# A change to a kernel

A Trainium2 kernel in Tile. Each change is traced through the code before it is run; then its result is given, and at the end why.

## The inputs

From the reference program:

~~~python
D_MODEL = 1024
BATCH = 1
SEQ = 512
DEPTH = 2
GRID_W = 64
CTX_LEN = 256
MIX_W = D_MODEL
FN_W = MIX_W // 4
FN_GROUPS = 4
FN_GD = FN_W // FN_GROUPS
NA_HD = 64
NA_W = 3 * MIX_W // 8
NA_HEADS = NA_W // NA_HD
NA_KH = 8
NA_KW = 16
GLA_HEADS = 4
GLA_V_W = MIX_W - FN_W - NA_W
GLA_DV = GLA_V_W // GLA_HEADS
GLA_QK_W = GLA_V_W // 2
GLA_DK = GLA_QK_W // GLA_HEADS
GLA_RANK = 16
GLA_GATE_NORM = 16.0
GLA_CHUNK = 64
ROPE_BASE = 10000.0
D_FF = ((8 * D_MODEL // 3 + 255) // 256) * 256
N_IN = FN_W + 3 * NA_W + 2 * GLA_QK_W + 2 * GLA_V_W + 2 * GLA_RANK
EPS = 1e-6
kernel_name = "hybrid_fnet_natten_gla_prefix_block"
F32 = jnp.float32
_drawn_inputs = setup_inputs
def setup_inputs(seed: int = 0) -> dict:
    key = jax.random.key(seed)
    ks = jax.random.split(key, 20)
    nrm = lambda k, shape, s: jax.random.normal(k, shape, F32) * s
    return {
        "x": nrm(ks[0], (BATCH, SEQ, D_MODEL), 1.0),
        "c": nrm(ks[1], (BATCH, D_MODEL), 1.0),
        "ctx": nrm(ks[2], (BATCH, CTX_LEN, D_MODEL), 1.0),
        "c_ctx": nrm(ks[3], (D_MODEL,), 1.0),
        "ada_w": nrm(ks[4], (DEPTH, D_MODEL, 6 * D_MODEL), 0.5 * D_MODEL ** -0.5),
        "ada_b": nrm(ks[5], (DEPTH, 6 * D_MODEL), 0.01),
        "norm_mix": 1.0 + nrm(ks[6], (DEPTH, D_MODEL), 0.02),
        "norm_ffn": 1.0 + nrm(ks[7], (DEPTH, D_MODEL), 0.02),
        "w_in": nrm(ks[8], (DEPTH, D_MODEL, N_IN), D_MODEL ** -0.5),
        "fnet_w": nrm(ks[9], (DEPTH, FN_W, FN_W), FN_W ** -0.5),
        "na_q_norm": 1.0 + nrm(ks[10], (DEPTH, NA_HD), 0.02),
        "na_k_norm": 1.0 + nrm(ks[11], (DEPTH, NA_HD), 0.02),
        "na_rpb": nrm(ks[12], (DEPTH, NA_HEADS, 2 * NA_KH - 1, 2 * NA_KW - 1), 0.1),
        "gla_alpha_w": nrm(ks[13], (DEPTH, 2, GLA_RANK, GLA_QK_W), GLA_RANK ** -0.5),
        "gla_alpha_b": nrm(ks[14], (DEPTH, 2, GLA_QK_W), 0.1),
        "gla_o_norm": 1.0 + nrm(ks[15], (DEPTH, GLA_DV), 0.02),
        "w_out": nrm(ks[16], (DEPTH, MIX_W, D_MODEL), MIX_W ** -0.5),
        "ffn_w1": nrm(ks[17], (DEPTH, D_MODEL, D_FF), D_MODEL ** -0.5),
        "ffn_w3": nrm(ks[18], (DEPTH, D_MODEL, D_FF), D_MODEL ** -0.5),
        "ffn_w2": nrm(ks[19], (DEPTH, D_FF, D_MODEL), D_FF ** -0.5),
    }
def setup_inputs(seed=0):
    import zlib
    import numpy as np
    out = dict(_drawn_inputs(seed))
    spreads = {}
    factors = {'ada_b': 3.68,
     'norm_mix': 7.434,
     'norm_ffn': 6.552,
     'na_q_norm': 8.0,
     'na_k_norm': 8.0,
     'na_rpb': 8.0,
     'gla_alpha_b': 7.155,
     'gla_o_norm': 8.0}
    for name, (base, spread) in spreads.items():
        noise = np.random.default_rng([zlib.crc32(name.encode()), seed]).standard_normal(out[name].shape)
        drawn = base * np.exp(spread * noise) if base else spread * noise
        out[name] = __import__('jax').numpy.asarray(drawn.astype(out[name].dtype))
    for name, factor in factors.items():
        out[name] = (out[name] * factor).astype(out[name].dtype)
    return out
~~~

## The kernel

This version passes the check below.

~~~python
from contextlib import ExitStack
import numpy as np
import concourse.bacc as bacc
import concourse.bass as bass
import concourse.tile as tile
from concourse import mybir
from concourse.bass_utils import run_bass_kernel_spmd
F32 = mybir.dt.float32
F32R = mybir.dt.float32r
U32 = mybir.dt.uint32
AF = mybir.ActivationFunctionType
ALU = mybir.AluOpType
AX = mybir.AxisListType.X
PSUM = bass.MemoryType.PSUM
DM = 1024
KD = 8
TL, TC = 512, 256
DEPTH = 2
NFF = 22
EPS = 1e-6
NEG = -1e30
FF_PARTS = ((0, 8), (8, 15), (15, 22))
def _consts():
    f = np.float32
    c = {}
    c["ident"] = np.eye(128, dtype=f)
    s = np.arange(128)[:, None]
    t = np.arange(128)[None, :]
    same = (s // 64) == (t // 64)
    c["tri"] = np.stack([same & (s <= t), same & (s > t), same & (s >= t), same & (s < t)], 1).astype(f)
    c["msk"] = np.stack([same & (t >= s), same & (t <= s)], 1).astype(f)
    c["ind"] = (np.arange(128)[:, None] // 64 == np.arange(2)[None, :]).astype(f)
    pos = np.arange(TL)
    inv = 10000.0 ** (-np.arange(12) / 12.0)
    cs = np.zeros((TL, 2, 2, 24))
    for half, p in enumerate((pos // 64, pos % 64)):
        ang = (p[:, None].astype(f) * inv.astype(f)[None, :]).astype(np.float64)
        cs[:, 0, half, :12] = np.cos(ang)
        cs[:, 0, half, 12:] = np.cos(ang)
        cs[:, 1, half, :12] = -np.sin(ang)
        cs[:, 1, half, 12:] = np.sin(ang)
    c["rope"] = cs.reshape(4, 128, 2, 48).transpose(1, 0, 2, 3).astype(f)
    i = np.arange(64)
    th = 2 * np.pi * ((i[:, None] * i[None, :]) % 64) / 64
    d64 = np.zeros((2, 128, 128))
    for b in range(2):
        sl = slice(64 * b, 64 * b + 64)
        d64[0, sl, sl] = np.cos(th) / 8.0
        d64[1, sl, sl] = -np.sin(th) / 8.0
    c["d64"] = d64.transpose(1, 0, 2).astype(f)
    for nm, L in (("dftl", TL), ("dftc", TC)):
        i = np.arange(L)
        th = 2 * np.pi * ((i[:, None] * i[None, :]) % L) / L
        m = np.stack([np.cos(th), np.sin(th)]) / np.sqrt(L)
        c[nm] = m.reshape(2, L // 256, 2, 128, L).transpose(0, 1, 3, 2, 4).astype(f)
    return c
def _rpb_index():
    out = np.full((2, 128, 256), -1, np.int64)
    for q in range(128):
        for k in range(256):
            blk, r2, ck = k // 128, (k % 128) // 16, k % 16
            r, cq = q // 16, 8 + q % 16
            kc = 16 * blk + ck
            if cq - 8 <= kc < cq + 8:
                out[0, q, k] = (r2 - r + 7) * 31 + (kc - cq + 15)
            piece, r, c8 = q // 64, (q % 64) // 8, q % 8
            if blk == piece:
                cq = c8 if piece == 0 else 56 + c8
                kc = ck if piece == 0 else 48 + ck
                dc = min(max(kc - cq, -15), 15)
                out[1, q, k] = (r2 - r + 7) * 31 + dc + 15
    return out
def _layout(inp):
    a = {k: np.asarray(v) for k, v in inp.items()}
    f = np.float32
    h = dict(_consts())
    kp = lambda w: w.reshape(KD, 128, -1).transpose(1, 0, 2)
    h["xt"] = kp(a["x"][0].T)
    h["cxt"] = kp(a["ctx"][0].T)
    h["cc"] = kp(np.stack([a["c"][0], a["c_ctx"]], 1))
    w = a["ada_w"].reshape(DEPTH, KD, 128, 3, 2048)
    h["adaw"] = w.transpose(0, 3, 1, 2, 4)
    h["adab"] = a["ada_b"].reshape(DEPTH, 48, 128).transpose(0, 2, 1)
    h["nmix"] = a["norm_mix"].reshape(DEPTH, KD, 128).transpose(0, 2, 1)
    h["nffn"] = a["norm_ffn"].reshape(DEPTH, KD, 128).transpose(0, 2, 1)
    w = a["w_in"]
    pts = np.cumsum([256, 384, 384, 384, 192, 192, 384, 384, 32])
    fx, nq, nk, nv, gq, gk, gv, gg, ga = np.split(w, pts[:-1], axis=2)
    tm = lambda z: z.reshape(DEPTH, 4, 2, 128, -1).transpose(0, 1, 3, 2, 4)
    h["wfx"] = tm(fx)
    h["wg0"] = tm(np.concatenate([gq, gk, ga], 2))
    h["wg"] = np.stack([tm(z) for z in (gv, gg, nk, nv, nq)], 1)
    h["fnw"] = a["fnet_w"].reshape(DEPTH, 2, 128, 256).transpose(0, 2, 1, 3)
    g = np.stack([a["na_q_norm"], a["na_k_norm"]], 2)
    h["nag"] = np.concatenate([g, g], 1)
    rp = np.concatenate([a["na_rpb"].reshape(DEPTH, 6, 465), np.full((DEPTH, 6, 1), NEG, f)], 2)
    h["rpb"] = rp[:, :, _rpb_index()].transpose(0, 1, 3, 2, 4)
    al = np.zeros((DEPTH, 33, 2, 192), f)
    al[:, 0:16, 0] = a["gla_alpha_w"][:, 0]
    al[:, 16:32, 1] = a["gla_alpha_w"][:, 1]
    al[:, 32] = a["gla_alpha_b"]
    h["alpha"] = al.reshape(DEPTH, 33, 384)
    h["ogain"] = np.tile(a["gla_o_norm"], (1, 4)).reshape(DEPTH, 1, 384)
    w = a["w_out"].reshape(DEPTH, KD, 128, 4, 256)
    h["woa"] = w[:, [5, 6, 7, 0, 1]].transpose(0, 3, 2, 1, 4)
    h["wob"] = w[:, 2:5].transpose(0, 3, 2, 1, 4)
    w = np.stack([a["ffn_w1"], a["ffn_w3"]], 1).reshape(DEPTH, 2, KD, 128, NFF, 128)
    h["w13"] = w.transpose(0, 4, 3, 1, 2, 5)
    w = a["ffn_w2"].reshape(DEPTH, NFF, 128, 4, 2, 128).transpose(0, 3, 2, 4, 1, 5)
    for i, (p, q) in enumerate(FF_PARTS):
        h[f"w2{i}"] = w[:, :, :, :, p:q]
    return {k: np.ascontiguousarray(v, dtype=f) for k, v in h.items()}
def hybrid_kernel(tc, d, out, dbg=None):
    nc = tc.nc
    ctx = ExitStack()
    V, S, G, T = nc.vector, nc.scalar, nc.gpsimd, nc.tensor
    def pool(stack, name, side=None, bufs=1, space=None):
        kw = {"space": space} if space is not None else {}
        if side:
            kw["side"] = side
        return stack.enter_context(tc.tile_pool(name=name, bufs=bufs, reuse_waits="tile", **kw))
    uid = [0]
    def mk(p, shape, dt=F32, tag=None, bufs=None):
        uid[0] += 1
        kw = {}
        if bufs:
            kw["bufs"] = bufs
        return p.tile(shape, dt, tag=tag or f"u{uid[0]}", name=f"{tag or 'u'}_{uid[0]}", **kw)
    def dump(name, ap):
        if dbg and name in dbg:
            nc.sync.dma_start(out=dbg[name], in_=ap)
    psp = pool(ctx, "psum", space=PSUM)
    PA = lambda: mk(psp, [128, 512], F32, "a", 3)
    PB = lambda: mk(psp, [128, 512], F32, "b", 3)
    PM = lambda: mk(psp, [128, 512], F32, "m", 2)
    turn = [0]
    def dense(kinds):
        turn[0] += 1
        return {"a": PA, "b": PB, "m": PM}[kinds[turn[0] % len(kinds)]]()
    def mm(o, l, r, start, stop):
        T.matmul(o, lhsT=l, rhs=r, start=start, stop=stop, skip_group_check=True)
    def mm3(o, lh, ll, rh, rl, start, stop):
        mm(o, lh, rh, start, False)
        mm(o, ll, rh, False, False)
        mm(o, lh, rl, False, stop)
    def tt(e, o, a, b, op):
        e.tensor_tensor(out=o, in0=a, in1=b, op=op)
    def stt(o, a, s, b, op0, op1):
        V.scalar_tensor_tensor(out=o, in0=a, scalar=s, in1=b, op0=op0, op1=op1)
    def act(o, i, f=AF.Identity, **kw):
        S.activation(out=o, in_=i, func=f, **kw)
    def split(src, h, l):
        act(h, src, AF.Copy)
        tt(V, l, src, h.bitcast(F32), ALU.subtract)
    cp = pool(ctx, "const", "left")
    def const(name, shape, dt=F32):
        t = mk(cp, shape, dt)
        nc.sync.dma_start(out=t, in_=d[name])
        return t
    c32 = mk(cp, [128, KD, 32])
    G.memset(c32, 0.0)
    cin = mk(cp, [128, KD, 2])
    nc.sync.dma_start(out=cin, in_=d["cc"])
    cth = mk(cp, [128, KD, 2])
    act(cth, cin, AF.Tanh, scale=0.5)
    cu = mk(cp, [128, KD, 2])
    stt(cu, cth, 1.0, cin, ALU.add, ALU.mult)
    V.tensor_scalar(out=c32[:, :, 0:2], in0=cu, scalar1=0.5, scalar2=None, op0=ALU.mult)
    ident = const("ident", [128, 128])
    ones = mk(cp, [128, 128])
    V.memset(ones, 1.0)
    mhalf = mk(cp, [128, 8])
    V.memset(mhalf, -0.5)
    def open_x(l, srcl, srcc):
        st_ = ExitStack()
        xp = pool(st_, f"x{l}", "left")
        xl = [mk(xp, [128, TL]) for _ in range(KD)]
        xc = [mk(xp, [128, TC]) for _ in range(KD)] if srcc is not None else None
        for k in range(KD):
            if xc:
                nc.scalar.dma_start(out=xc[k], in_=srcc[:, k])
            nc.scalar.dma_start(out=xl[k], in_=srcl[:, k])
        return st_, xl, xc
    xst, xl, xc = open_x("in", d["xt"], d["cxt"])
    modT = [mk(cp, [128, 2, 48]) for _ in range(DEPTH)]
    smod = [mk(cp, [128, 2, 2, KD]) for _ in range(DEPTH)]
    def ada(l, q, rawp, bufs, PS):
        ps = PS()
        for k in range(KD):
            w = mk(rawp, [128, 4, 512], F32, "adaw", bufs)
            nc.sync.dma_start(out=w, in_=d["adaw"][l, q, k])
            for j in range(4):
                mm(ps[32 * j:32 * j + 32, :], c32[:, k, :], w[:, j, :], k == 0, k == KD - 1)
        sb = mk(rawp, [128, 512], F32, "adas", 1)
        act(sb, ps, AF.Copy)
        tp = PS()
        for i in range(4):
            T.transpose(tp[:, 128 * i:128 * i + 128], sb[:, 128 * i:128 * i + 128], ident)
        v = tp.rearrange("p (i j s) -> p s i j", i=4, j=4)
        for s in range(2):
            tt(V, modT[l][:, s, 16 * q:16 * q + 16].rearrange("p (j i) -> p i j", i=4), v[:, s],
               adab[l][:, 16 * q:16 * q + 16].rearrange("p (j i) -> p i j", i=4), ALU.add)
            if q == 0:
                stt(smod[l][:, s, 0], modT[l][:, s, 8:16], 1.0, nmix[l], ALU.add, ALU.mult)
            if q == 2:
                stt(smod[l][:, s, 1], modT[l][:, s, 32:40], 1.0, nffn[l], ALU.add, ALU.mult)
    adab, nmix, nffn = [], [], []
    for l in range(DEPTH):
        for lst, nm, n in ((adab, "adab", 48), (nmix, "nmix", KD), (nffn, "nffn", KD)):
            t = mk(cp, [128, n])
            nc.sync.dma_start(out=t, in_=d[nm][l])
            lst.append(t)
    drp = pool(ctx, "scratch", space=bass.MemoryType.DRAM)
    def norm_mod(xs, n, sc, sh, hs, tp):
        big = lambda tag, bufs: mk(tp, [128, TL], F32, tag, bufs)[:, :n]
        acc = big("nacc", 1)
        act(acc, xs[0], AF.Square)
        for k in range(1, KD):
            sq = big("nsq", 2)
            act(sq, xs[k], AF.Square)
            tt(V, acc, acc, sq, ALU.add)
        nt = n // 128
        sp = PA()
        for t in range(nt):
            mm(sp[:, t:t + 1], acc[:, 128 * t:128 * t + 128], ones[:, 0:1], t == 0, True)
        ms = mk(tp, [128, 4], F32, "nms", 2)
        V.tensor_scalar(out=ms[:, :nt], in0=sp[:, :nt], scalar1=1.0 / DM, scalar2=EPS, op0=ALU.mult, op1=ALU.add)
        rs = mk(tp, [128, 4], F32, "nrs", 2)
        tt(G, rs[:, :nt], ms[:, :nt], mhalf[:, :nt], ALU.pow)
        dg = big("ndg", 1).rearrange("p (a b) -> p a b", b=128)
        tt(V, dg, ident[:, None, :].to_broadcast([128, nt, 128]), rs[:, :nt, None].to_broadcast([128, nt, 128]),
           ALU.mult)
        rb = PA()
        mm(rb[:, :n], ones, dg.rearrange("p a b -> p (a b)"), True, True)
        for k in range(KD):
            t_ = big("nt", 2)
            stt(t_, xs[k], sc[:, k:k + 1], rb[:, :n], ALU.mult, ALU.mult)
            act(hs[k][:, 0], t_, AF.Identity, bias=sh[:, k:k + 1])
            stt(hs[k][:, 1], t_, sh[:, k:k + 1], hs[k][:, 0].bitcast(F32), ALU.add, ALU.subtract)
    def wload(p, src, shape, rb=2, hb=2, cap=None):
        n = int(np.prod(shape))
        cap = cap or n
        r = mk(p, [128, cap], F32, "raw", rb)[:, :n]
        nc.sync.dma_start(out=r, in_=src)
        hh = mk(p, [128, cap], F32R, "wh", hb)[:, :n]
        ll = mk(p, [128, cap], F32R, "wl", hb)[:, :n]
        split(r, hh, ll)
        pat = {2: "p (a b) -> p a b", 3: "p (a b c) -> p a b c"}[len(shape)]
        kw = dict(zip("abc", shape))
        return hh.rearrange(pat, **kw), ll.rearrange(pat, **kw)
    tri = const("tri", [128, 4, 128])
    msk = const("msk", [128, 2, 128])
    ind = const("ind", [128, 2])
    rope = const("rope", [128, 4, 2, 48])
    d64 = const("d64", [128, 2, 128])
    def lconst(nm, l, shape):
        t = mk(cp, shape, F32, "l_" + nm, 1)
        src = d[nm][l]
        nc.sync.dma_start(out=t, in_=src.to_broadcast(shape) if nm == "ogain" else src)
        return t
    for l in range(DEPTH):
        last = l == DEPTH - 1
        ctx_q = not last
        tiles = [0, 1, 2, 3, 4, 5]
        qtiles = tiles if ctx_q else tiles[2:]
        scr = {n: mk(drp, [TL + TC, 384], F32, f"scr_{n}{l}") for n in "kvqg"}
        p1 = ExitStack()
        hp = pool(p1, f"h{l}", "right")
        wp = pool(p1, f"w{l}", "right")
        hl = [mk(hp, [128, 2, TL], F32R) for _ in range(KD)]
        hc = [mk(hp, [128, 2, TC], F32R) for _ in range(KD)]
        nst_ = ExitStack()
        np0 = pool(nst_, f"n{l}", "left")
        if l == 0:
            ada(0, 0, np0, 4, PA)
        norm_mod(xc, TC, smod[l][:, 1, 0], modT[l][:, 1, 0:8], hc, np0)
        norm_mod(xl, TL, smod[l][:, 0, 0], modT[l][:, 0, 0:8], hl, np0)
        nst_.close()
        xst.close()
        alpha = lconst("alpha", l, [33, 384])
        nag = lconst("nag", l, [128, 2])
        qg = mk(cp, [128, 1], F32, "qg", 1)
        stt(qg, nag[:, 0:1], 0.125, nag[:, 1:2], ALU.mult, ALU.mult)
        ogb = lconst("ogain", l, [128, 384])
        fnw = lconst("fnw", l, [128, 2, 256])
        tp = pool(p1, f"t{l}", "right")
        zst, gst, s1 = ExitStack(), ExitStack(), ExitStack()
        zp = pool(zst, f"z{l}", "left")
        gp = pool(gst, f"gla{l}", "left")
        s1p = pool(s1, f"gs{l}", "left")
        def ht(k, part, i):
            if i < 2:
                return hc[k][:, part, 128 * i:128 * i + 128]
            return hl[k][:, part, 128 * i - 256:128 * i - 128]
        def wgroup(src, cols):
            return [wload(wp, src[i], (2, cols), 2, 5, 832) for i in range(4)]
        def group(src, cols, specs, evac):
            w = wgroup(src, cols)
            for i, c0 in specs:
                ps = dense("mb")[:, :cols - c0]
                for k in range(KD):
                    wh, wl = w[k // 2]
                    mm3(ps, ht(k, 0, i), ht(k, 1, i), wh[:, k % 2, c0:], wl[:, k % 2, c0:], k == 0, k == KD - 1)
                evac(i, ps)
        gqk = {}
        gv = {i: mk(gp, [128, 384], F32, f"gv{i}") for i in tiles}
        aT = mk(gp, [33, 768])
        V.memset(aT[32:33, :], 1.0)
        def ev_qk(i, ps):
            gqk[i] = mk(gp, [128, 8, 48], F32, "gqk", 6)
            ga = mk(tp, [128, 32], F32, "ga", 2)
            if i >= 2:
                raw = mk(tp, [128, 8, 48], F32, "raw_qk", 1)
                act(raw.rearrange("p a b -> p (a b)"), ps[:, :384], AF.Copy)
                act(ga, ps[:, 384:416], AF.Copy)
                t = i - 2
                t1 = mk(tp, [128, 8, 48], F32, "rp1", 1)
                t2 = mk(tp, [128, 8, 48], F32, "rp2", 1)
                cb = rope[:, t, 0][:, None, :].to_broadcast([128, 8, 48])
                tt(G, t1, raw, cb, ALU.mult)
                r4 = raw.rearrange("p a (h u w) -> p a h u w", h=2, u=2)
                o4 = t2.rearrange("p a (h u w) -> p a h u w", h=2, u=2)
                s4 = rope[:, t, 1].rearrange("p (h u w) -> p h u w", h=2, u=2)
                for u in range(2):
                    tt(G, o4[:, :, :, u], r4[:, :, :, 1 - u],
                       s4[:, None, :, u].to_broadcast([128, 8, 2, 12]), ALU.mult)
                tt(G, gqk[i], t1, t2, ALU.add)
            else:
                c0 = 0 if ctx_q else 192
                act(gqk[i].rearrange("p a b -> p (a b)")[:, c0:], ps[:, 0:384 - c0], AF.Copy)
                act(ga, ps[:, 384 - c0:416 - c0], AF.Copy)
            tps = PA()
            T.transpose(tps[:32, 0:128], ga, ident)
            act(aT[0:32, 128 * i:128 * i + 128], tps[:32, 0:128], AF.Copy)
        both = [(i, 0) for i in tiles]
        qonly = [(i, 0) for i in qtiles]
        group(d["wg0"][l], 416, [(i, 0 if i in qtiles else 192) for i in tiles], ev_qk)
        group(d["wg"][l, 0], 384, both, lambda i, ps: act(gv[i], ps, AF.Copy))
        npad = 2
        kend = [mk(s1p, [128, 8, 64]) for _ in range(npad)]
        glp = [mk(s1p, [128, 8, 64]) for _ in range(npad)]
        qin = {i: mk(gp, [128, 8, 64]) for i in qtiles}
        kin = {i: mk(gp, [128, 8, 64]) for i in qtiles}
        for t in kend + glp + list(qin.values()) + list(kin.values()):
            G.memset(t[:, :, 48:64], 0.0)
        st = {c: mk(gp, [128, 4, 96]) for c in range(12)}
        dec = mk(gp, [128, 6, 4, 2])
        v3 = lambda a: a.rearrange("p (a b) -> p a b", b=48)
        v4 = lambda a: a.rearrange("p (s a b) -> p s a b", s=2, a=4)
        p4 = lambda a: a[:, :, 0:48].rearrange("p (s a) b -> p s a b", s=2)
        for n, i in enumerate(tiles):
            zps = PA()[:, :384]
            mm(zps, aT[:, 128 * i:128 * i + 128], alpha, True, True)
            ab = mk(s1p, [128, 384], F32, "ab", 2)
            act(ab, zps, AF.Abs)
            act(ab, ab, AF.Exp, scale=-1.0)
            act(ab, ab, AF.Ln, bias=1.0)
            gl = glp[n % npad]
            stt(gl[:, :, 0:48], v3(zps), 0.0, v3(ab), ALU.min, ALU.subtract)
            dps = PA()
            for dp in range(4):
                mm(dps[:, 2 * dp:2 * dp + 2], gl[:, 2 * dp:2 * dp + 2, :].rearrange("p a b -> p (a b)"), ind,
                   dp == 0, True)
            act(dec[:, i].rearrange("p a b -> p (a b)"), dps[:, 0:8], AF.Exp, scale=1.0 / 16)
            bs = PA()[:, :384]
            for dr in range(2):
                mm(v3(bs)[:, 4 * dr:4 * dr + 4], tri[:, 2 * dr + 1], gl[:, 4 * dr:4 * dr + 4, 0:48], dr == 0, True)
            ee = mk(s1p, [128, 384], F32, "ee", 1)
            act(ee, bs, AF.Exp, scale=1.0 / 16)
            kb = gqk[i][:, 4:8][:, None].to_broadcast([128, 2, 4, 48])
            ke = kend[n % npad]
            tt(V, p4(ke), kb, v4(ee), ALU.mult)
            if i in qtiles:
                bi = PA()[:, :384]
                for dr in range(2):
                    mm(v3(bi)[:, 4 * dr:4 * dr + 4], tri[:, 2 * dr], gl[:, 4 * dr:4 * dr + 4, 0:48], dr == 0, True)
                eb = mk(s1p, [128, 384], F32, "eb", 1)
                act(eb, bi, AF.Exp, scale=1.0 / 16)
                en = mk(s1p, [128, 384], F32, "en", 1)
                act(en, bi, AF.Exp, scale=-1.0 / 16)
                qb = gqk[i][:, 0:4][:, None].to_broadcast([128, 2, 4, 48])
                tt(V, p4(qin[i]), qb, v4(eb), ALU.mult)
                tt(V, p4(kin[i]), kb, v4(en), ALU.mult)
            for ch in range(2):
                rows = slice(64 * ch, 64 * ch + 64)
                kv = PA()[:, :384]
                for dp in range(4):
                    for hh in range(2):
                        h = 2 * (dp % 2) + hh
                        mm(kv[64 * hh:64 * hh + 64, 96 * dp:96 * dp + 96], ke[rows, 2 * dp + hh],
                           gv[i][rows, 96 * h:96 * h + 96], dp == 0, True)
                act(st[2 * i + ch].rearrange("p a b -> p (a b)"), kv, AF.Copy)
        order = [list(range(12)), [3, 2, 1, 0] + list(range(11, 3, -1))]
        for n in range(1, 12):
            for dr in range(2):
                c, pr = order[dr][n], order[dr][n - 1]
                for pa in range(2):
                    dp = 2 * dr + pa
                    stt(st[c][:, dp], st[pr][:, dp], dec[:, c // 2, dp, c % 2:c % 2 + 1], st[c][:, dp],
                        ALU.mult, ALU.add)
        prev = [{order[dr][n]: order[dr][n - 1] for n in range(1, 12)} for dr in range(2)]
        def headnorm(dst, ps):
            sq = mk(tp, [128, 384], F32, "hsq", 1)
            act(sq, ps, AF.Square)
            ss = mk(tp, [128, 6], F32, "hss", 2)
            V.tensor_reduce(out=ss, in_=sq.rearrange("p (h e) -> p h e", h=6), op=ALU.add, axis=AX)
            V.tensor_scalar(out=ss, in0=ss, scalar1=1.0 / 64, scalar2=EPS, op0=ALU.mult, op1=ALU.add)
            rs = mk(tp, [128, 6], F32, "hrs", 2)
            tt(G, rs, ss, mhalf[:, :6], ALU.pow)
            tt(V, dst.rearrange("p (h e) -> p h e", h=6), ps.rearrange("p (h e) -> p h e", h=6),
               rs[:, :, None].to_broadcast([128, 6, 64]), ALU.mult)
        def ev_scr(nm):
            def ev(i, ps):
                dst = mk(tp, [128, 384], F32, "nst", 2)
                if nm in "kq":
                    headnorm(dst, ps)
                elif nm == "v":
                    act(dst, ps, AF.Copy)
                else:
                    th = mk(tp, [128, 384], F32, "gth", 1)
                    act(th, ps, AF.Tanh, scale=0.5)
                    stt(th, th, 1.0, ps, ALU.add, ALU.mult)
                    tt(G, dst, th, ogb, ALU.mult)
                nc.sync.dma_start(out=scr[nm][128 * i:128 * i + 128], in_=dst)
            return ev
        group(d["wg"][l, 1], 384, qonly, ev_scr("g"))
        group(d["wg"][l, 2], 384, both, ev_scr("k"))
        group(d["wg"][l, 3], 384, both, ev_scr("v"))
        group(d["wg"][l, 4], 384, qonly, ev_scr("q"))
        zl = [mk(zp, [128, 2, TL], F32R) for _ in range(2)]
        zc = [mk(zp, [128, 2, TC], F32R) for _ in range(2)] if ctx_q else None
        w = wgroup(d["wfx"][l], 256)
        for m in range(2):
            sl = slice(128 * m, 128 * m + 128)
            for (hs, n, z) in ((hc, TC, zc), (hl, TL, zl)):
                if z is None:
                    continue
                ps = dense("mb")[:, :n]
                for k in range(KD):
                    wh, wl = w[k // 2]
                    mm3(ps, wh[:, k % 2, sl], wl[:, k % 2, sl], hs[k][:, 0], hs[k][:, 1], k == 0, k == KD - 1)
                split(ps, z[m][:, 0], z[m][:, 1])
        p1.close()
        s1.close()
        if l == 0:
            dump("gv2", gv[2])
        yst = ExitStack()
        yp = pool(yst, f"y{l}", "right")
        ygl = [mk(yp, [128, 2, 3, 128], F32R) for _ in range(4)]
        ygc = [mk(yp, [128, 2, 3, 128], F32R) for _ in range(2)] if ctx_q else None
        yfl = [mk(yp, [128, 2, TL], F32R) for _ in range(2)]
        yfc = [mk(yp, [128, 2, TC], F32R) for _ in range(2)] if ctx_q else None
        s2 = ExitStack()
        s2p = pool(s2, f"gt{l}", "left")
        fst = ExitStack()
        fp = pool(fst, f"f{l}", "right")
        attm = [mk(s2p, [128, 2, 2, 128]) for _ in range(2)]
        attb = [mk(s2p, [128, 2, 2, 128]) for _ in range(2)]
        for t in attm + attb:
            G.memset(t, 0.0)
        for n, i in enumerate(qtiles):
            gu = mk(s2p, [128, 384], F32, "gu", 2)
            nc.sync.dma_start(out=gu, in_=scr["g"][128 * i:128 * i + 128])
            kT = mk(s2p, [128, 4, 128], F32, "kT", 2)
            qT = mk(s2p, [128, 4, 128], F32, "qT", 2)
            for src, dst, sc in ((kin[i], kT, 1.0), (qin[i], qT, 48.0 ** -0.5)):
                ps = PB()
                for dp in range(4):
                    T.transpose(ps[:, 128 * dp:128 * dp + 128], src[:, 2 * dp:2 * dp + 2].rearrange("p a b -> p (a b)"),
                                ident)
                act(dst.rearrange("p a b -> p (a b)"), ps, AF.Copy, scale=sc)
            am = [attm[n % 2], attb[n % 2]]
            for hh in range(2):
                r = slice(64 * hh, 64 * hh + 64)
                at = PA()
                for dp in range(4):
                    mm(at[:, 128 * dp:128 * dp + 128], kT[r, dp], qT[r, dp], dp == 0, True)
                for dr in range(2):
                    V.copy_predicated(am[dr][:, hh], msk[:, dr].bitcast(U32)[:, None].to_broadcast([128, 2, 128]),
                                      at[:, 256 * dr:256 * dr + 256].rearrange("p (a b) -> p a b", a=2))
            asum = mk(s2p, [128, 2, 2, 128], F32, "asum", 2)
            tt(G, asum, am[0], am[1], ALU.add)
            sq = mk(s2p, [128, 384], F32, "osq", 1)
            oo = []
            for hh in range(2):
                r = slice(64 * hh, 64 * hh + 64)
                o = PB()[:, :192]
                oo.append(o)
                for pa in range(2):
                    h = 2 * pa + hh
                    mm(o[:, 96 * pa:96 * pa + 96], asum[:, hh, pa], gv[i][:, 96 * h:96 * h + 96], pa == 0, False)
                for dr in range(2):
                    for pa in range(2):
                        dp = 2 * dr + pa
                        for ch in range(2):
                            c = 2 * i + ch
                            if c in prev[dr]:
                                mm(o[64 * ch:64 * ch + 64, 96 * pa:96 * pa + 96], qT[r, dp, 64 * ch:64 * ch + 64],
                                   st[prev[dr][c]][r, dp], False, dr == 1)
                act(sq[:, 192 * hh:192 * hh + 192], o, AF.Square)
            ss = mk(s2p, [128, 4], F32, "oss", 2)
            V.tensor_reduce(out=ss, in_=sq.rearrange("p (h e) -> p h e", h=4), op=ALU.add, axis=AX)
            V.tensor_scalar(out=ss, in0=ss, scalar1=4.0 / 96, scalar2=4.0 * EPS, op0=ALU.mult, op1=ALU.add)
            rs = mk(s2p, [128, 4], F32, "ors", 2)
            tt(G, rs, ss, mhalf[:, :4], ALU.pow)
            y = mk(s2p, [128, 384], F32, "oy", 2)
            for hh in range(2):
                for pa in range(2):
                    h, j = 2 * pa + hh, 2 * hh + pa
                    sl = slice(96 * h, 96 * h + 96)
                    stt(y[:, sl], oo[hh][:, 96 * pa:96 * pa + 96], rs[:, j:j + 1], gu[:, sl], ALU.mult, ALU.mult)
            yt = PA()
            for m in range(3):
                T.transpose(yt[:, 128 * m:128 * m + 128], y[:, 128 * m:128 * m + 128], ident)
            dst = ygc[i] if i < 2 else ygl[i - 2]
            split(yt[:, 0:384].rearrange("p (a b) -> p a b", a=3), dst[:, 0], dst[:, 1])
        mw = mk(fp, [128, 2, 2, 512], F32R)
        for k in range(2):
            ps = PM()
            for c in range(2):
                mm(ps[:, 256 * c:256 * c + 256], d64[:, c], fnw[:, k], c == 0, True)
            split(ps, mw[:, 0, k], mw[:, 1, k])
        for (z, n, nm, yf) in ((zc, TC, "dftc", yfc), (zl, TL, "dftl", yfl)):
            if z is None:
                continue
            nt = n // 128
            abt = []
            for t in range(nt):
                ps = PM()
                for k in range(2):
                    sl = slice(128 * t, 128 * t + 128)
                    mm3(ps, z[k][:, 0, sl], z[k][:, 1, sl], mw[:, 0, k], mw[:, 1, k], k == 0, k == 1)
                a = mk(fp, [128, 2, 512], F32R, "ab", 4)
                split(ps, a[:, 0], a[:, 1])
                abt.append(a)
            ps = [PM()[:, :n] for _ in range(2)]
            for u in range(nt // 2):
                for c in range(2):
                    dh, dl = wload(fp, d[nm][c, u], (2, n), 1, 2, 1024)
                    for t2 in range(2):
                        t = 2 * u + t2
                        for m in range(2):
                            sl = slice(256 * c + 128 * m, 256 * c + 128 * m + 128)
                            mm3(ps[m], abt[t][:, 0, sl], abt[t][:, 1, sl], dh[:, t2], dl[:, t2],
                                t == 0 and c == 0, t == nt - 1 and c == 1)
            for m in range(2):
                split(ps[m], yf[m][:, 0], yf[m][:, 1])
        if l == 0:
            ada(0, 1, fp, 1, PM)
        fst.close()
        s2.close()
        gst.close()
        zst.close()
        xst, xl, xc = open_x(l, xsrc, d["cxt"] if ctx_q else None) if l else open_x(l, d["xt"], d["cxt"])
        ynp = pool(yst, f"yn{l}", "right")
        ynl = [mk(ynp, [128, 2, TL], F32R) for _ in range(3)]
        ync = [mk(ynp, [128, 2, TC], F32R) for _ in range(3)] if ctx_q else None
        wop = pool(yst, f"wo{l}", "right")
        nst = ExitStack()
        np_ = pool(nst, f"na{l}", "left")
        kn, vn, qn = {}, {}, {}
        for nm, dst in (("k", kn), ("v", vn), ("q", qn)):
            grid = scr[nm][TC:].rearrange("(r c) f -> r c f", r=8)
            for j in range(6):
                if nm == "q" and j >= 4 and not ctx_q:
                    continue
                t = dst[j] = mk(np_, [128, 384], F32, f"{nm}n{j}")
                if j >= 4:
                    nc.sync.dma_start(out=t, in_=scr[nm][128 * j - 512:128 * j - 384])
                elif nm != "q":
                    nc.sync.dma_start(out=t, in_=grid[:, 16 * j:16 * j + 16])
                elif j < 3:
                    nc.sync.dma_start(out=t, in_=grid[:, 8 + 16 * j:24 + 16 * j])
                else:
                    for g in range(2):
                        nc.sync.dma_start(out=t[64 * g:64 * g + 64], in_=grid[:, 56 * g:56 * g + 8])
        for pr in range(3):
            heads = (2 * pr, 2 * pr + 1)
            cols = slice(128 * pr, 128 * pr + 128)
            BI = {}
            for h in heads:
                bi = mk(np_, [128, 3, 256], F32, "bias", 2)
                nc.sync.dma_start(out=bi[:, 0:2], in_=d["rpb"][l, h])
                G.memset(bi[:, 2], 0.0)
                BI[h] = bi
            def heads_T(src, j0, nj, hi, lo, gain):
                ps = PB()[:, :128 * nj]
                for j in range(nj):
                    T.transpose(ps[:, 128 * j:128 * j + 128], src[j0 + j][:, cols], ident)
                if gain is None:
                    split(ps, hi, lo)
                else:
                    act(hi, ps, AF.Copy, scale=gain)
                    stt(lo, ps, gain, hi.bitcast(F32), ALU.mult, ALU.subtract)
            qt = mk(np_, [128, 2, 768 if ctx_q else 512], F32R, "qt", 2)
            kt_ = mk(np_, [128, 2, 768], F32R, "kt", 2)
            for (j0, nj) in ((0, 4), (4, 2)):
                sl = slice(128 * j0, 128 * (j0 + nj))
                heads_T(kn, j0, nj, kt_[:, 0, sl], kt_[:, 1, sl], None)
                if j0 == 0 or ctx_q:
                    heads_T(qn, j0, nj, qt[:, 0, sl], qt[:, 1, sl], qg)
            def scores(o, hh, q0, k, start, stop):
                r = slice(64 * hh, 64 * hh + 64)
                mm3(o, qt[r, 0, q0:q0 + 128], qt[r, 1, q0:q0 + 128], k(kt_[r, 0]), k(kt_[r, 1]), start, stop)
            def probs_T(p):
                ps = PB()
                for j in range(4):
                    T.transpose(ps[:, 128 * j:128 * j + 128], p[:, 128 * j:128 * j + 128], ident)
                pT = mk(np_, [128, 4, 128], F32, "pT", 3)
                turn[0] += 1
                if turn[0] % 2:
                    act(pT.rearrange("p a b -> p (a b)"), ps, AF.Copy)
                else:
                    V.tensor_copy(pT.rearrange("p a b -> p (a b)"), ps)
                return pT
            yps = PM()
            for b in range(4):
                PT = {}
                for h in heads:
                    sp = PA()
                    if b < 3:
                        loc = lambda k: k[:, 128 * b:128 * b + 256]
                    else:
                        loc = lambda k: k[:, 0:512].rearrange("p (a b) -> p a b", a=4)[:, 0::3]
                    scores(sp[:, 0:256], h % 2, 128 * b, loc, True, True)
                    scores(sp[:, 256:512], h % 2, 128 * b, lambda k: k[:, 512:768], False, True)
                    mx = mk(np_, [128, 1], F32, "mx", 4)
                    s = mk(np_, [128, 512], F32, "s", 2)
                    v = 0 if b < 3 else 1
                    V.tensor_tensor_reduce(out=s.rearrange("p (a b) -> p a b", a=2),
                                           in0=sp.rearrange("p (a b) -> p a b", a=2),
                                           in1=BI[h][:, v::2 - v][:, 0:2], op0=ALU.add, op1=ALU.max,
                                           scale=1.0, scalar=-3e38, accum_out=mx)
                    nm = mk(np_, [128, 1], F32, "nm", 4)
                    G.tensor_scalar(out=nm, in0=mx, scalar1=-1.0, scalar2=None, op0=ALU.mult)
                    p = mk(np_, [128, 512], F32, "p", 2)
                    sm = mk(np_, [128, 1], F32, "sml", 4)
                    act(p, s, AF.Exp, bias=nm, accum_out=sm)
                    rc = mk(np_, [128, 1], F32, "rcl", 4)
                    V.reciprocal(out=rc, in_=sm)
                    V.tensor_scalar(out=p, in0=p, scalar1=rc, scalar2=None, op0=ALU.mult)
                    PT[h] = probs_T(p)
                blks = ((b, b + 1) if b < 3 else (0, 3)) + (4, 5)
                for kt in range(4):
                    for h in heads:
                        hh = h % 2
                        mm(yps[64 * hh:64 * hh + 64, 128 * b:128 * b + 128],
                           vn[blks[kt]][:, 64 * h:64 * h + 64], PT[h][:, kt], kt == 0, kt == 3)
            src = yps[:, 0:384].rearrange("p (b r c) -> p r b c", b=3, r=8)
            hi = ynl[pr][:, 0].rearrange("p (r c) -> p r c", r=8)
            lo = ynl[pr][:, 1].rearrange("p (r c) -> p r c", r=8)
            mid = lambda a: a[:, :, 8:56].rearrange("p r (b c) -> p r b c", b=3)
            split(src, mid(hi), mid(lo))
            src = yps[:, 384:512].rearrange("p (g r c) -> p g r c", g=2, r=8)
            edge = lambda a: a.rearrange("p r (g c) -> p g r c", g=8)[:, 0::7]
            split(src, edge(hi), edge(lo))
            if ctx_q:
                yps = PM()
                for h in heads:
                    sp = PA()
                    for t in range(2):
                        scores(sp[:, 256 * t:256 * t + 256], h % 2, 512 + 128 * t, lambda k: k[:, 512:768], t == 0, True)
                    s3 = sp.rearrange("p (a b) -> p a b", a=2)
                    nm = mk(np_, [128, 2], F32, "nmx", 4)
                    V.tensor_reduce(out=nm, in_=s3, op=ALU.max, axis=AX, negate=True)
                    p = mk(np_, [128, 512], F32, "p", 2)
                    sm = mk(np_, [128, 2], F32, "sm", 4)
                    for t in range(2):
                        act(p[:, 256 * t:256 * t + 256], s3[:, t], AF.Exp, bias=nm[:, t:t + 1],
                            accum_out=sm[:, t:t + 1])
                    rc = mk(np_, [128, 2], F32, "rc", 4)
                    V.reciprocal(out=rc, in_=sm)
                    for t in range(2):
                        V.tensor_scalar(out=p[:, 256 * t:256 * t + 256], in0=p[:, 256 * t:256 * t + 256],
                                        scalar1=rc[:, t:t + 1], scalar2=None, op0=ALU.mult)
                    pT = probs_T(p)
                    hh = h % 2
                    for kt in range(2):
                        mm(yps[64 * hh:64 * hh + 64, 0:256], vn[4 + kt][:, 64 * h:64 * h + 64], pT[:, kt::2],
                           kt == 0, kt == 1)
                split(yps[:, 0:256], ync[pr][:, 0], ync[pr][:, 1])
        gm = lambda s, k: modT[l][:, s, 16 + k:17 + k]
        def wout(src, nk, nm, yl, yc, kinds):
            for mc in range(8 // nm):
                wh, wl = wload(wop, src[mc], (nk, 128 * nm), 2, 2, 1280)
                for mi in range(nm):
                    m = mc * nm + mi
                    sl = slice(128 * mi, 128 * mi + 128)
                    for (n, ys, xs, s) in ((TC, yc, xc, 1), (TL, yl, xl, 0)):
                        if ys is None:
                            continue
                        ps = dense(kinds)[:, :n]
                        if nk == 5:
                            for t in range(n // 128):
                                for j in range(3):
                                    o = ps[:, 128 * t:128 * t + 128]
                                    mm3(o, wh[:, j, sl], wl[:, j, sl], ys[0][t][:, 0, j], ys[0][t][:, 1, j],
                                        j == 0 and t == 0, False)
                            for j in range(2):
                                mm3(ps, wh[:, 3 + j, sl], wl[:, 3 + j, sl], ys[1][j][:, 0], ys[1][j][:, 1], False, j == 1)
                        else:
                            for j in range(3):
                                mm3(ps, wh[:, j, sl], wl[:, j, sl], ys[j][:, 0], ys[j][:, 1], j == 0, j == 2)
                        stt(xs[m], ps, gm(s, m), xs[m], ALU.mult, ALU.add)
        wout(d["woa"][l], 5, 2, (ygl, yfl), (ygc, yfc) if ctx_q else None, "m")
        if l == 0:
            ada(0, 2, wop, 2, PB)
        wout(d["wob"][l], 3, 2, ynl, ync, "mba")
        nst.close()
        yst.close()
        if l == 0:
            dump("x1", xl[0])
            dump("xc1", xc[0])
        p4_ = ExitStack()
        hp = pool(p4_, f"fh{l}", "right")
        gpool = pool(p4_, f"fg{l}", "right")
        wp = pool(p4_, f"fw{l}", "right")
        tp = pool(p4_, f"ft{l}", "right")
        hl = [mk(hp, [128, 2, TL], F32R) for _ in range(KD)]
        hc = [mk(hp, [128, 2, TC], F32R) for _ in range(KD)] if ctx_q else None
        nst_ = ExitStack()
        np0 = pool(nst_, f"fn{l}", "left")
        if ctx_q:
            norm_mod(xc, TC, smod[l][:, 1, 1], modT[l][:, 1, 24:32], hc, np0)
        norm_mod(xl, TL, smod[l][:, 0, 1], modT[l][:, 0, 24:32], hl, np0)
        nst_.close()
        if not last:
            xsrc = mk(drp, [128, KD, TL], F32, f"xs{l}")
        adst = ExitStack()
        adp = pool(adst, f"ad{l}", "left")
        streams = ([(TC, hc, xc, 1)] if ctx_q else []) + [(TL, hl, xl, 0)]
        for pi, (f0, f1) in enumerate(FF_PARTS):
            gs = {n: [] for n, _, _, _ in streams}
            for f in range(f0, f1):
                wh, wl = wload(wp, d["w13"][l, f], (2, KD, 128), 2, 2, 2048)
                for n, hs, xs, s in streams:
                    if n == TL:
                        p1_, p3_ = dense("abmbabma"), dense("abmbabma")
                    else:
                        bank = dense("abmbabma")
                        p1_, p3_ = bank[:, :n], bank[:, n:2 * n]
                    for wi, ps in ((0, p1_), (1, p3_)):
                        for k in range(KD):
                            mm3(ps, wh[:, wi, k], wl[:, wi, k], hs[k][:, 0], hs[k][:, 1],
                                k == 0 and (wi == 0 or n == TL), k == KD - 1)
                    t_ = mk(tp, [128, n], F32, f"ft{n}", 2)
                    act(t_, p1_, AF.Tanh, scale=0.5)
                    stt(t_, t_, 1.0, p1_, ALU.add, ALU.mult)
                    stt(t_, t_, 0.5, p3_, ALU.mult, ALU.mult)
                    g = mk(gpool, [128, 2, n], F32R, f"g{n}", 8)
                    split(t_, g[:, 0], g[:, 1])
                    gs[n].append(g)
            if not last:
                ada(l + 1, pi, adp, 1, PA)
            nf = f1 - f0
            for mc in range(4):
                wh, wl = wload(wp, d[f"w2{pi}"][l, mc], (2, nf, 128), 2, 2, 2048)
                for mi in range(2):
                    m = 2 * mc + mi
                    for n, hs, xs, s in streams:
                        ps = dense("abmbabma")[:, :n]
                        for f in range(nf):
                            mm3(ps, wh[:, mi, f], wl[:, mi, f], gs[n][f][:, 0], gs[n][f][:, 1], f == 0, f == nf - 1)
                        stt(xs[m], ps, modT[l][:, s, 40 + m:41 + m], xs[m], ALU.mult, ALU.add)
                        if pi == len(FF_PARTS) - 1 and n == TL:
                            nc.sync.dma_start(out=out[:, m] if last else xsrc[:, m], in_=xl[m])
        p4_.close()
        adst.close()
    xst.close()
    ctx.close()
_OUT = (128, KD, TL)
def kernel(**inputs):
    arrays = _layout(inputs)
    nc = bacc.Bacc("TRN2", target_bir_lowering=False, num_devices=1)
    d = {n: nc.dram_tensor(f"in_{n}", a.shape, F32, kind="ExternalInput").ap() for n, a in arrays.items()}
    out = nc.dram_tensor("out_t", _OUT, F32, kind="ExternalOutput").ap()
    with tile.TileContext(nc) as tc:
        hybrid_kernel(tc, d, out)
    r = run_bass_kernel_spmd(nc, [{f"in_{n}": a for n, a in arrays.items()}], core_ids=[0])
    o = r.results[0]["out_t"]
    return np.ascontiguousarray(o.transpose(2, 1, 0).reshape(1, TL, DM))
~~~

## The check

Each version is built for the chip and then run in the instruction-level simulator with its race detector on. The run must end, and the outputs must be finite and agree with the reference within bounds. A version can fail by a data race, a semaphore race, a deadlock, NaN or inf, wrong values, a read of memory that it has not written, or a refusal by the build. The simulator fills memory that was never written with NaN and refuses most reads of bytes that still belong to an earlier tile. Tile gives a tile its slot at its first write; tiles of one tag take their slots in the order in which the code first writes them, while other ready work may be reordered; a deadlock over slots is found when the kernel is built.

## Change 1, to the kernel above

~~~diff
--- before.py
+++ after.py
@@ -184,13 +184,25 @@
     xst, xl, xc = open_x("in", d["xt"], d["cxt"])
     modT = [mk(cp, [128, 2, 48]) for _ in range(DEPTH)]
     smod = [mk(cp, [128, 2, 2, KD]) for _ in range(DEPTH)]
-    def ada(l, q, rawp, bufs, PS):
-        ps = PS()
-        for k in range(KD):
+    def ada_steps(l, qs, rawp, bufs, PS):
+        chunks = [(q, k) for q in qs for k in range(KD)]
+        def load(q, k):
             w = mk(rawp, [128, 4, 512], F32, "adaw", bufs)
             nc.sync.dma_start(out=w, in_=d["adaw"][l, q, k])
+            return w
+        nxt = load(*chunks[0])
+        for n, (q, k) in enumerate(chunks):
+            yield
+            w, nxt = nxt, None
+            if k == 0:
+                ps = PS()
             for j in range(4):
                 mm(ps[32 * j:32 * j + 32, :], c32[:, k, :], w[:, j, :], k == 0, k == KD - 1)
+            if n + 1 < len(chunks):
+                nxt = load(*chunks[n + 1])
+            if k == KD - 1:
+                ada_finish(l, q, ps, rawp, PS)
+    def ada_finish(l, q, ps, rawp, PS):
         sb = mk(rawp, [128, 512], F32, "adas", 1)
         act(sb, ps, AF.Copy)
         tp = PS()
@@ -272,7 +284,8 @@
         nst_ = ExitStack()
         np0 = pool(nst_, f"n{l}", "left")
         if l == 0:
-            ada(0, 0, np0, 4, PA)
+            for _ in ada_steps(0, (0,), np0, 4, PA):
+                pass
         norm_mod(xc, TC, smod[l][:, 1, 0], modT[l][:, 1, 0:8], hc, np0)
         norm_mod(xl, TL, smod[l][:, 0, 0], modT[l][:, 0, 0:8], hl, np0)
         nst_.close()
@@ -288,6 +301,7 @@
         zp = pool(zst, f"z{l}", "left")
         gp = pool(gst, f"gla{l}", "left")
         s1p = pool(s1, f"gs{l}", "left")
+        steps = ada_steps(0, (1, 2), s1p, 1, PA) if l == 0 else iter(())
         def ht(k, part, i):
             if i < 2:
                 return hc[k][:, part, 128 * i:128 * i + 128]
@@ -302,12 +316,14 @@
                     wh, wl = w[k // 2]
                     mm3(ps, ht(k, 0, i), ht(k, 1, i), wh[:, k % 2, c0:], wl[:, k % 2, c0:], k == 0, k == KD - 1)
                 evac(i, ps)
+                if i % 2:
+                    next(steps, None)
         gqk = {}
         gv = {i: mk(gp, [128, 384], F32, f"gv{i}") for i in tiles}
         aT = mk(gp, [33, 768])
         V.memset(aT[32:33, :], 1.0)
         def ev_qk(i, ps):
-            gqk[i] = mk(gp, [128, 8, 48], F32, "gqk", 6)
+            gqk[i] = mk(gp, [128, 8, 48], F32, "gqk", 3)
             ga = mk(tp, [128, 32], F32, "ga", 2)
             if i >= 2:
                 raw = mk(tp, [128, 8, 48], F32, "raw_qk", 1)
@@ -334,8 +350,6 @@
             act(aT[0:32, 128 * i:128 * i + 128], tps[:32, 0:128], AF.Copy)
         both = [(i, 0) for i in tiles]
         qonly = [(i, 0) for i in qtiles]
-        group(d["wg0"][l], 416, [(i, 0 if i in qtiles else 192) for i in tiles], ev_qk)
-        group(d["wg"][l, 0], 384, both, lambda i, ps: act(gv[i], ps, AF.Copy))
         npad = 2
         kend = [mk(s1p, [128, 8, 64]) for _ in range(npad)]
         glp = [mk(s1p, [128, 8, 64]) for _ in range(npad)]
@@ -348,10 +362,10 @@
         v3 = lambda a: a.rearrange("p (a b) -> p a b", b=48)
         v4 = lambda a: a.rearrange("p (s a b) -> p s a b", s=2, a=4)
         p4 = lambda a: a[:, :, 0:48].rearrange("p (s a) b -> p s a b", s=2)
-        for n, i in enumerate(tiles):
+        def stage1(n, i):
             zps = PA()[:, :384]
             mm(zps, aT[:, 128 * i:128 * i + 128], alpha, True, True)
-            ab = mk(s1p, [128, 384], F32, "ab", 2)
+            ab = mk(s1p, [128, 384], F32, "ab", 1)
             act(ab, zps, AF.Abs)
             act(ab, ab, AF.Exp, scale=-1.0)
             act(ab, ab, AF.Ln, bias=1.0)
@@ -390,6 +404,11 @@
                         mm(kv[64 * hh:64 * hh + 64, 96 * dp:96 * dp + 96], ke[rows, 2 * dp + hh],
                            gv[i][rows, 96 * h:96 * h + 96], dp == 0, True)
                 act(st[2 * i + ch].rearrange("p a b -> p (a b)"), kv, AF.Copy)
+        def ev_gla(i, ps):
+            ev_qk(i, ps)
+            stage1(i, i)
+        group(d["wg"][l, 0], 384, both, lambda i, ps: act(gv[i], ps, AF.Copy))
+        group(d["wg0"][l], 416, [(i, 0 if i in qtiles else 192) for i in tiles], ev_gla)
         order = [list(range(12)), [3, 2, 1, 0] + list(range(11, 3, -1))]
         for n in range(1, 12):
             for dr in range(2):
@@ -440,6 +459,8 @@
                     wh, wl = w[k // 2]
                     mm3(ps, wh[:, k % 2, sl], wl[:, k % 2, sl], hs[k][:, 0], hs[k][:, 1], k == 0, k == KD - 1)
                 split(ps, z[m][:, 0], z[m][:, 1])
+        for _ in steps:
+            pass
         p1.close()
         s1.close()
         if l == 0:
@@ -545,8 +566,6 @@
                                 t == 0 and c == 0, t == nt - 1 and c == 1)
             for m in range(2):
                 split(ps[m], yf[m][:, 0], yf[m][:, 1])
-        if l == 0:
-            ada(0, 1, fp, 1, PM)
         fst.close()
         s2.close()
         gst.close()
@@ -703,8 +722,6 @@
                                 mm3(ps, wh[:, j, sl], wl[:, j, sl], ys[j][:, 0], ys[j][:, 1], j == 0, j == 2)
                         stt(xs[m], ps, gm(s, m), xs[m], ALU.mult, ALU.add)
         wout(d["woa"][l], 5, 2, (ygl, yfl), (ygc, yfc) if ctx_q else None, "m")
-        if l == 0:
-            ada(0, 2, wop, 2, PB)
         wout(d["wob"][l], 3, 2, ynl, ync, "mba")
         nst.close()
         yst.close()
@@ -728,6 +745,7 @@
             xsrc = mk(drp, [128, KD, TL], F32, f"xs{l}")
         adst = ExitStack()
         adp = pool(adst, f"ad{l}", "left")
+        steps = iter(()) if last else ada_steps(l + 1, (0, 1, 2), adp, 1, PA)
         streams = ([(TC, hc, xc, 1)] if ctx_q else []) + [(TL, hl, xl, 0)]
         for pi, (f0, f1) in enumerate(FF_PARTS):
             gs = {n: [] for n, _, _, _ in streams}
@@ -750,8 +768,7 @@
                     g = mk(gpool, [128, 2, n], F32R, f"g{n}", 8)
                     split(t_, g[:, 0], g[:, 1])
                     gs[n].append(g)
-            if not last:
-                ada(l + 1, pi, adp, 1, PA)
+                next(steps, None)
             nf = f1 - f0
             for mc in range(4):
                 wh, wl = wload(wp, d[f"w2{pi}"][l, mc], (2, nf, 128), 2, 2, 2048)
@@ -764,6 +781,8 @@
                         stt(xs[m], ps, modT[l][:, s, 40 + m:41 + m], xs[m], ALU.mult, ALU.add)
                         if pi == len(FF_PARTS) - 1 and n == TL:
                             nc.sync.dma_start(out=out[:, m] if last else xsrc[:, m], in_=xl[m])
+        for _ in steps:
+            pass
         p4_.close()
         adst.close()
     xst.close()
~~~

### Trace

1. Hunks in order.
 - `ada` becomes the generator `ada_steps` plus `ada_finish`. It uses tags `adaw` and `adas`, and one PSUM tile from `PS` that is held over eight steps.
 - The layer 0 prologue drains `ada_steps(0, (0,), np0, 4, PA)`.
 - A new `steps` over q = 1, 2 uses `s1p`, one buffer and PSUM tag "a".
 - `group` calls `next(steps, None)` after odd tiles.
 - `gqk` goes from 6 to 3 buffers and `ab` from 2 to 1.
 - The gate loop becomes `stage1(n, i)`, called from `ev_gla`. The gv group now precedes the wg0 group.
 - `steps` is drained before `p1.close()`.
 - `ada(0, 1, fp, ...)` and `ada(0, 2, wop, ...)` go.
 - In the FFN, `ada(l + 1, pi, adp, 1, PA)` becomes one step per `f`, with a drain at the end.

2. Generator, first trips. The first `next` runs `nxt = load(*chunks[0])` and stops at `yield`. The second sets `w`, takes `ps = PS()` at k = 0, issues four matmuls, then `nxt = load(*chunks[1])`. With one `adaw` slot, does the second load overwrite weights still being read? The new tile's first write needs the old tile's release, which depends on all its accessors, and those four matmuls are the last of them. They precede the load in code, so the wait points backwards. At the last chunk `n + 1 < len(chunks)` is false and no stray load is made.

3. Count for layer 0, phase 1. Six groups (gv, wg0, g, k, v, q) each visit tiles 0 to 5, and `if i % 2` fires at 1, 3, 5: 18 calls. Call 1 only loads; call m processes chunk m-2. Call 17 processes chunk 15, the last of 16, and ends the generator. Call 18 returns None. Chunk 7 calls `ada_finish` for q = 1, chunk 15 for q = 2. So modT columns 16:32 and 32:48 and `smod[0][:, s, 1]` are written before `wout` reads `gm` and before the FFN norm reads them. `smod[..., 1]` at q = 2 reads 32:40, just written.

4. Count in the layer 0 FFN. `f` runs 22 times: call 1 loads, calls 2 to 22 process chunks 0 to 20. The final `for _ in steps` processes 21, 22 and 23, so q = 2 finishes before `adst.close()` frees `adaw` memory. Layer 1 first reads modT[1] after that. In layer 1 `steps` is `iter(())` in both places, so `next` gives None.

5. PSUM state across steps. The held tile is a whole 2 KiB bank, [128, 512] fp32. Its matmuls write quadrants 32j with start only at k = 0. Could a foreign start clear its bits between steps? The Trainium skill's PSUM page limits the clear to the bank that holds the output, times the quadrants written. The interleaved tiles (`zps`, `kv`, `p1_`) are other tiles in other banks, since two live tiles never share one. The accumulation survives the interleaving.

6. Can the held tile starve tag "a" (three slots)? One is held, two remain.
 - In a gla tile the order is tps, zps, dps, bs, bi, kv, kv. Each is written by PE and read by ACT or DVE at once, and none needs another "a" tile to open before its own reads. Two free slots suffice, because slots are given at first write from the free ones.
 - In `ada_finish`, `act(sb, ps)` is the last reader of `ps`, then `tp` takes a slot. At most two are in use by ada.
 - In the FFN, "abmbabma" at indices 7 then 0 gives `p1_` = a and `p3_` = a together. With the held ada tile that is exactly 3. The TC `bank` of the same `f` is finished by its `stt` lines earlier in code, so it is released without needing anything later. No fourth simultaneous tile occurs; the w2 loop opens one at a time. The cycle suspected here does not form.

7. The sync queue. A load of chunk n+1 waits for PE matmuls of chunk n, and later `wload` DMAs may sit behind it. PE needs those later weights only after chunk n's matmuls in code order. The raw weights of the current group were issued before. Delay, not a cycle.

8. Reordered gate stage. `stage1(i, i)` reads `aT` columns 128i, written by `ev_qk(i)` just before, with row 32 from `V.memset(aT[32:33, :], 1.0)`. It reads `gqk[i]`, written in `ev_qk(i)`, and all of `gv[i]`, because the gv group now runs first. In layer 1 for i < 2, `ev_qk` fills only flat columns 192:384, which is `[:, 4:8]`; `kb` reads just that, and `qb` stands under `if i in qtiles`. No unwritten read there.

9. Buffers reduced. Tile i+3 of `gqk` needs `stage1(i)`'s readers (`kb`, `qb`), which precede it in code. No later line reads `gqk`. For `ab`, Abs, Exp, Ln and the `stt` into `gl` all finish within one trip; the next trip's write waits on that `stt`. `kend` and `glp` alternate by n % 2 with n = i, as before, and their padding columns 48:64 are memset before the first group call. `qin` and `kin` also get their padding there.

10. Names. `kend`, `st`, `dec`, `v3`, `p4` are assigned above `stage1`'s first call, and both moved `group` calls follow `ev_gla`. `group` reads `steps` at call time; the FFN's rebinding comes after the last `group` call of that layer. The recurrence over `st` still follows both groups. `adab` and `nffn` are filled before any step runs.

11. Space in phase 1, layer 0, in bytes per partition.
 - cp: c32 1024, cin/cth/cu 192, ident and ones 1024, mhalf 32, modT 768, smod 256, adab 384, nmix and nffn 128, tri 2048, msk 1024, ind 32, rope 1536, d64 1024, alpha 1536, nag and qg 64, ogain 1536, fnw 2048: 14656.
 - h: 8·4096 + 8·2048 = 49152. w: 12 slots · 3328 = 39936.
 - t: ga 256, raw_qk/rp1/rp2 4608, hsq 1536, hss and hrs 128, nst 3072, gth 1536: 11136.
 - z: 12288.
 - gla: gqk 4608, gv 9216, aT 3072, qin and kin 24576, st 18432, dec 192: 60096.
 - gs: kend and glp 8192, ab/ee/eb/en 6144, adaw 8192, adas 2048: 24576.
 Sum 211840. The SBUF page gives about 208 KiB usable. It fits by about 1,000, small tiles counted at 32-byte granularity. Coarser padding would threaten this; the exact reserve is not printed. One more `ab` or `gqk` slot (1536) would exceed it.

12. Other phases. `fp` and `wop` lose `adaw` and `adas`; `adp` keeps one slot of each. Layer 1 creates no ada tile in `s1p` and has fewer `qin`/`kin`. Nothing there grows.

13. Removed blocks and operands. The old calls left no manual waits, and their results are now produced earlier than any reader. Operand kinds are the old ones: DMA to SBUF, fp32 matmul to PSUM, ACT copy out, transposes, DVE add with a single PSUM input. Legal as written, with unchanged arithmetic.

14. Weighing. No certain fault was found. The residual risks are the tight SBUF total (a refusal) and then a slot cycle over tag "a". The riskiest new access is the ada accumulator held in "a" across FFN steps; the release of `bank` by its `stt` reads, before `p1_` and `p3_` open, closes it. The forecast is that the version builds and agrees with the reference.

Verdict before the run: it passes the check (chance of passing: 85 in 100).

### Result

The version passed the check.

## Why change 1 passed

A near version deadlocked:

~~~text
DeadlockException: Deadlock detected!
Tile l_alpha_1442_9190 (needed by I-9191, InstDMACopy from kernel.py::271) is waiting for a slot of tag 'l_alpha' of pool 'const' (bufs=1); all of that tag's slots are held by l_alpha_112_364.
Tile qg_1444_9194 (needed by I-9195, InstTensorScalarPtr from kernel.py::149) is waiting for a slot of tag 'qg' of pool 'const' (bufs=1); all of that tag's slots are held by qg_114_368.
Tile gqk_153_548 (needed by I-558, InstTensorTensor from kernel.py::147) is waiting for a slot of tag 'gqk' of pool 'gla0' (bufs=3); all of that tag's slots are held by gqk_137_443, gqk_141_475, gqk_146_509.
[cut]
~~~

From that version to this one:

~~~diff
--- before.py
+++ after.py
@@ -351,6 +351,4 @@
         both = [(i, 0) for i in tiles]
         qonly = [(i, 0) for i in qtiles]
-        group(d["wg0"][l], 416, [(i, 0 if i in qtiles else 192) for i in tiles], ev_qk)
-        group(d["wg"][l, 0], 384, both, lambda i, ps: act(gv[i], ps, AF.Copy))
         npad = 2
         kend = [mk(s1p, [128, 8, 64]) for _ in range(npad)]
@@ -365,5 +363,5 @@
         v4 = lambda a: a.rearrange("p (s a b) -> p s a b", s=2, a=4)
         p4 = lambda a: a[:, :, 0:48].rearrange("p (s a) b -> p s a b", s=2)
-        for n, i in enumerate(tiles):
+        def stage1(n, i):
             zps = PA()[:, :384]
             mm(zps, aT[:, 128 * i:128 * i + 128], alpha, True, True)
@@ -407,4 +405,9 @@
                            gv[i][rows, 96 * h:96 * h + 96], dp == 0, True)
                 act(st[2 * i + ch].rearrange("p a b -> p (a b)"), kv, AF.Copy)
+        def ev_gla(i, ps):
+            ev_qk(i, ps)
+            stage1(i, i)
+        group(d["wg"][l, 0], 384, both, lambda i, ps: act(gv[i], ps, AF.Copy))
+        group(d["wg0"][l], 416, [(i, 0 if i in qtiles else 192) for i in tiles], ev_gla)
         order = [list(range(12)), [3, 2, 1, 0] + list(range(11, 3, -1))]
         for n in range(1, 12):
~~~

The riskiest place is `mk(gp, [128, 8, 48], F32, "gqk", 3)`: six tiles share three slots, and each slot frees only after the tile's readers, `kb` and `qb`, have run. The passing version keeps this right with `ev_gla`, which calls `ev_qk(i, ps)` and then `stage1(i, i)`. So the readers of tile i stand in the code before tile i+3 is first written. Putting the gv group first lets `stage1` read a finished `gv[i]`.

The near version ran `ev_qk` for all six tiles, then the gv group, then the loop holding the readers. Its message shows the result: `gqk_153_548`, needed by an `InstTensorTensor` (likely `tt(G, gqk[i], t1, t2, ALU.add)` of tile 3), waits on three slots held by the first three tiles. Their readers come after tiles 3 to 5. The `l_alpha` and `qg` lines are likely later-layer tiles stuck behind this. The message is cut and does not print the pair that closes the cycle; which wait keeps the loop's readers from being moved ahead is not shown.

The rule, from the message and Tile's slot order: a tag needs each slot's last reader reachable before the tile that reuses it.

On a chip. No chip run of this version is shown, and a pass in the simulator leaves that open.

The trace in hindsight. The forecast was right. Step 9 decided it: `stage1(i)`'s readers precede tile i+3; step 8 adds that gv runs first.

Step 14 is false: "the release of `bank` by its `stt` reads, before `p1_` and `p3_` open, closes it". When `p1_` and `p3_` both fall on tag "a" (indices 7 and 0), `bank` is index 6, tag "m". Three slots suffice: the held ada tile plus those two.

Step 11 recounts to 211840 bytes, about 1,000 under about 208 KiB; its granularity and reserve rest on unprinted builder lines. The pass settles that space doubt and the doubt over tag "a".

To carry over. When a change cuts a tag's buffers below the number of tiles a loop writes, check that each tile's readers come in the code before the tile that takes its slot, and move producer and consumer into one trip if they do not.
